# A change to a kernel

A Trainium2 kernel in raw Bass. Each change is traced through the code before it is run; then its result is given, and at the end why.

## The inputs

From the reference program:

~~~python
D_MODEL = 1024
BATCH = 1
SEQ = 512
DEPTH = 1
DEC_BATCH = 8
DEC_SEQ = 4
PAST_LEN = 2048
PAGE_SIZE = 128
MIX_WIDTH = D_MODEL
GROUP_WIDTH = MIX_WIDTH // 4
CONV_W = 4
MOBA_HEADS = 4
MOBA_DH = GROUP_WIDTH // MOBA_HEADS
MOBA_BLOCK = 256
MOBA_TOPK = 3
MOBA_QBLOCK = 128
SSM_HEADS = 4
SSM_HEADDIM = GROUP_WIDTH // SSM_HEADS
SSM_GROUPS = 2
SSM_DSTATE = 128
SSM_CHUNK = 128
SSM_CONV_DIM = GROUP_WIDTH + 2 * SSM_GROUPS * SSM_DSTATE
HGRN_HEADS = 4
HGRN_DK = GROUP_WIDTH // HGRN_HEADS
HGRN_DV = GROUP_WIDTH // HGRN_HEADS
GDN_HEADS = 4
GDN_DK = GROUP_WIDTH // GDN_HEADS
GDN_DV = GROUP_WIDTH // GDN_HEADS
GDN_CONV_DIM = 3 * GROUP_WIDTH
LIN_CHUNK = 64
N_MEM = 256
X_HEADS = 4
X_DH = D_MODEL // X_HEADS
FFN_HIDDEN = -(-8 * D_MODEL // (3 * 256)) * 256
IN_COLS = sum(IN_SIZES)
kernel_name = 'hybrid_moba_ssd_hgrn2_gdn_decoder_step'
~~~

The reference program's inputs, by name, type and shape:

~~~text
x_prompt: float32 [1, 512, 1024]
x_sample: float32 [8, 4, 1024]
mem_prompt: float32 [1, 256, 1024]
cache_moba_k: float32 [1, 160, 128, 4, 64]
cache_moba_v: float32 [1, 160, 128, 4, 64]
page_table: int32 [8, 16]
cache_mem_k: float32 [1, 8, 256, 4, 256]
cache_mem_v: float32 [1, 8, 256, 4, 256]
state_ssm_conv: float32 [1, 8, 3, 768]
state_ssm: float32 [1, 8, 4, 64, 128]
state_hgrn: float32 [1, 8, 4, 64, 64]
state_gdn_conv: float32 [1, 8, 3, 768]
state_gdn: float32 [1, 8, 4, 64, 64]
n_mix_pre: float32 [1, 1024]
n_mix_post: float32 [1, 1024]
w_in: float32 [1, 1024, 3852]
w_out: float32 [1, 1024, 1024]
ssm_conv_w: float32 [1, 4, 768]
ssm_conv_b: float32 [1, 768]
ssm_dt_bias: float32 [1, 4]
ssm_a_log: float32 [1, 4]
ssm_d: float32 [1, 4]
ssm_norm: float32 [1, 256]
hgrn_lb_raw: float32 [1, 256]
hgrn_norm: float32 [1, 64]
gdn_conv_w: float32 [1, 4, 768]
gdn_a_log: float32 [1, 4]
gdn_dt_bias: float32 [1, 4]
gdn_norm: float32 [1, 64]
n_x_pre: float32 [1, 1024]
n_x_post: float32 [1, 1024]
mem_norm: float32 [1, 1024]
w_xq: float32 [1, 1024, 1024]
w_xkv: float32 [1, 1024, 2048]
w_xo: float32 [1, 1024, 1024]
n_f_pre: float32 [1, 1024]
n_f_post: float32 [1, 1024]
w_gu: float32 [1, 1024, 5632]
w_down: float32 [1, 2816, 1024]
~~~

## The kernel

This version passes the check below. Parts that the changes do not touch are left out, as marked.

~~~python
from contextlib import ExitStack
import concourse.bass as bass
from concourse import mybir
F32 = mybir.dt.float32
F32R = mybir.dt.float32r
I32 = mybir.dt.int32
ALU = mybir.AluOpType
ACT = mybir.ActivationFunctionType
AXX = mybir.AxisListType.X
P = 128
D = 1024
KD = D // P
SEQ = 512
NB, TS = 8, 4
NS = NB * TS
T = SEQ + NS
HT = T // 2
GW = D // 4
H = 4
DH = GW // H
PAGE, NPAGE = 128, 16
MOBA_BLOCK = 256
NBLK = PAGE * NPAGE // MOBA_BLOCK
PAST = PAGE * NPAGE
# ... lines 25 to 30 left out
SCALE = DH ** -0.5
XSCALE = XDH ** -0.5
SLOPE = [2.0 ** (-8.0 * (h + 1) / H) for h in range(H)]
C_MQ, C_MK, C_MV, C_Z, C_XBC, C_HQ, C_HF, C_HI, C_HG, C_GQKV, C_GZ = 0, 2, 4, 6, 8, 14, 16, 18, 20, 22, 28
# ... lines 35 to 37 left out
TILES = [(i * P, P, 7) for i in range(SEQ // P)] + [(SEQ, NS, 2)]
# ... lines 39 to 42 left out
def build(nc, a, o):
# ... lines 44 to 47 left out
    def S(name):
        if name not in sems:
            sems[name] = ctx.enter_context(nc.semaphore(name))
        return sems[name]
    with ctx:
        def sb(name, shape, dt=F32):
            return ctx.enter_context(nc.sbuf_tensor(name, shape, dt))
        def sb2(name, shape):
            at = (nc.sbuf_base + 31) // 32 * 32
            return sb(name, shape), nc.alloc_sbuf_tensor_at(name + "_parts", shape, F32R, offset=at)
        XT = sb("XT", [P, KD, T])
        XN, XN_R = sb2("XN", [P, KD * T])
        OM, OM_R = sb2("OM", [P, KD, T])
        PROJ, PROJ_R = sb2("PROJ", [P, NPROJ * T])
        NW, NH, WSZ = 3, 3, 8 * P
        W = sb("W", [P, NW * WSZ])
# ... lines 64 to 70 stand in the diff
        PTAB = sb("PTAB", [1, P], I32)
        PS = [ctx.enter_context(nc.psum_tensor(f"PS{i}", [P, 2, 512], F32)) for i in range(4)]
        def bank(i):
            return PS[i // 2][:, i % 2, :]
        def pair(i):
            return PS[i][:, :, 0:HT]
        def carve(buf, at, *shape):
            n = 1
            for s in shape:
                n *= s
            v = buf[:, at:at + n]
            if len(shape) == 2:
                v = v.rearrange("p (a b) -> p a b", b=shape[1])
            elif len(shape) == 3:
                v = v.rearrange("p (a b c) -> p a b c", b=shape[1], c=shape[2])
            return v
        class Carver:
            def __init__(self, buf, at=0, size=None):
                self.buf, self.at = buf, at
            def __call__(self, *shape):
                v = carve(self.buf, self.at, *shape)
                n = 1
                for s in shape:
                    n *= s
                self.at += n
                assert self.at <= self.buf.shape[1], (self.at, self.buf.shape)
                return v
        proj = PROJ[:, :].rearrange("p (c t) -> p c t", t=T)
        xn = XN[:, :].rearrange("p (c t) -> p c t", t=T)
        c = Carver(CN)
# ... lines 101 to 114 left out
        sm = Carver(SM, NROWS)
# ... lines 116 to 146 left out
        def raw_chunk(n):
            return W[:, n % NW * WSZ:n % NW * WSZ + chunks[n][1] * chunks[n][2]]
        def load_chunks(eng, n0, n1):
            for n in range(n0, n1):
                src, nk, ncol, _, _ = chunks[n]
# ... lines 152 to 156 left out
        def split_hi(s, upto, end=None):
            for n in range(parts_made["hi"], min(upto, len(chunks) if end is None else end)):
                _, nk, ncol, _, _ = chunks[n]
                s.wait_ge(S(f"weights_in{n % NW}"), 16 * (n // NW + 1))
                if n >= NH:
                    s.wait_ge(S(chunks[n - NH][3]), chunks[n - NH][4])
                nc.scalar.activation(W_HI[:, n % NH, 0:nk * ncol], raw_chunk(n), ACT.Copy)\
                    .then_inc(S("weights_hi"), 1)
                parts_made["hi"] = n + 1
        def split_lo(g, upto):
            for n in range(parts_made["lo"], min(upto, len(chunks))):
                _, nk, ncol, _, _ = chunks[n]
                g.wait_ge(S("weights_hi"), n + 1)
                nc.gpsimd.tensor_tensor(W_LO[:, n % NH, 0:nk * ncol], raw_chunk(n),
                                        W_HI[:, n % NH, 0:nk * ncol].bitcast(F32), ALU.subtract).then_inc(S("weights_split"), 1)
                parts_made["lo"] = n + 1
        def weights(pe, n):
            _, nk, ncol, _, _ = chunks[n]
            pe.wait_ge(S("weights_split"), n + 1)
            return [b[:, n % NH, 0:nk * ncol].rearrange("p (k n) -> p k n", n=ncol) for b in (W_HI, W_LO)]
# ... lines 177 to 182 left out
        def tr(out, in_, k):
            return nc.tensor.transpose(out, in_, ident[0:k, 0:k])
# ... lines 185 to 187 left out
        def link(ins, e="v"):
            links[e] += 1
            ins.then_inc(S(chain_name[e]), 1)
            chain_eng[e].wait_ge(S(chain_name[e]), links[e])
        def after(eng, name):
            eng.wait_ge(S("stage_ended"), 3 * (STAGES.index(name) + 1))
        V, A, G = nc.vector, nc.scalar, nc.gpsimd
        cumtok = sm(NT, 8)
        rsq = sb("RSQ", [P, T])
        mp_dist = rsq[:, 0:SEQ]
# ... lines 198 to 207 left out
        rows_t = SC[0:H, 4 * T:8 * T].rearrange("p (c t) -> p c t", t=T)
        rows_d = OM[0:H, 2:4, :]
        rawc = carve(SC, 0, 4, T)
        cw_in = carve(SC, 16 * T, 12, 27)
        cw_out = OM[0:27, 0:3, :].rearrange("p a b -> p (a b)")[:, 0:12 * P]
        m = Carver(SC)
        kvs = m(2 * GW)
        kvtok = m(4, 2 * GW)
        mp_s = m(4, SEQ)
        mp_pt = OM[:, 2:4, 0:SEQ]
# ... lines 218 to 224 stand in the diff
        ms_kown = m(2, NS)
        ms_gate = m(8)
        ms_gt = m(8, 8)
        ms_eq = m(8, 8)
# ... lines 229 to 234 stand in the diff
        ms_qp = m(2, NB, 32)
        ms_o = ms_qp.rearrange("p a b c -> p a (b c)")
        ms_vown = m(2 * P)
        ms_pown = m(P)
        ms_rowtmp = sm(NS)
        mr = sm(1)
        tr_ = sm(1)
        g8 = sm(NB)
        cr = sm(1)
        ltm = sm(8, 8)
        xc = proj[:, C_XBC:C_XBC + 6, :]
# ... lines 246 to 248 left out
        m = Carver(SC, NS)
# ... lines 250 to 258 left out
        s_g = carve(SC, 8528, 2 * P), carve(SC, 8528 + 2 * P, 2 * P)
        s_h0 = carve(XN, 4 * T, NB, 2, P)
        s_dec = sm(2, NB)
        m = Carver(SC)
        h_b = proj[:, C_HF:C_HF + 2, :]
# ... lines 264 to 269 left out
        m = Carver(SC)
# ... lines 271 to 282 left out
        g_norm = XN[0:H, 1216:1216 + T], SC[0:H, 8528:8528 + T]
        m = Carver(XN, 4 * T)
# ... lines 285 to 289 left out
        memt = carve(SC, 0, KD, MEM)
        memn = carve(SC, KD * MEM, KD, MEM)
# ... lines 292 to 295 left out
        m = Carver(SC)
        cx_s = m(4, MEM)
        cx_pt = m(2, 2, SEQ)
# ... lines 299 to 302 left out
        cx_o = carve(SC, 0, 2, D)
        cx_qp = carve(XN, 0, KD, NB, 32)
        cx_slots = [carve(PROJ, 6 * D + KD * T, 2 * D), carve(PROJ, 8 * D + KD * T, 2 * D), carve(SC, 9200 - 2 * D, 2 * D),
# ... lines 306 to 309 left out
        f_g = carve(SC, 14 * T, 2, T)
# ... lines 311 to 314 left out
        def pages_sem(n):
            return S(f"pages{n % NPG}_in"), 64 * (n // NPG + 1)
        def load_pages(eng, quarters):
            for n in quarters:
# ... lines 319 to 322 left out
                m_ = n - NPG
                if 0 <= m_ < 32:
                    eng.wait_ge(S("satt_turned"), 2 * m_ + 2)
                elif m_ >= 32:
# ... lines 327 to 329 left out
                for i in range(4):
                    eng.dma_start(pages[:, n % NPG, i, :],
# ... lines 332 to 334 left out
        def _(sp):
            def ld(dst, src, name):
                sp.dma_start(dst, src).then_inc(S(name), 16)
# ... lines 338 to 366 left out
            load_pages(sp, [n for n in range(NPG) if issuer(n) == "sync"])
            sp.dma_start(s_h0, a["state_ssm"][0].rearrange("b (c e) q n -> (e q) b c n", e=2)).then_inc(S("state_in"), 16)
            sp.wait_ge(S("kv_out"), NT)
            for kv in range(2):
                for i in range(4):
                    ld(o["moba_kp" if kv == 0 else "moba_vp"][0, 0].rearrange("s h d -> s (h d)")[i * P:(i + 1) * P, :],
                       kvtok[:, i, kv * GW:(kv + 1) * GW], "moba_kv_out")
                ld(o["moba_ks" if kv == 0 else "moba_vs"][0].rearrange("b t h d -> (b t) (h d)"),
                   kvs[0:NS, kv * GW:(kv + 1) * GW], "moba_kv_out")
            load_pages(sp, [n for n in range(NPG, 64) if issuer(n) == "sync"])
# ... lines 377 to 447 left out
        def g_prompt_table(g):
# ... lines 449 to 452 left out
            fill(mp_dist, [[-1, SEQ]], 384, 1, ALU.is_ge, NEG).then_inc(S("mp_table"), 1)
        def g_moba_tables(g):
# ... lines 455 to 469 left out
            G.tensor_copy(ms_bias[:, PAST:PAST + NS], ms_bias[:, PAST:PAST + NS].bitcast(I32)).then_inc(S("ms_tables"), 1)
        def tt(out, x, y, op):
            return V.tensor_tensor(out, x, y, op)
        def bc(ap, shape):
            return ap.to_broadcast(shape)
# ... lines 475 to 494 left out
        def root_scalar(s, n):
            SUMS["s"] += 1
            s.wait_ge(S("norm_sum"), SUMS["s"])
            A.activation(rsq[:, 0:n].rearrange("p (j t) -> p j t", j=2), PS[0][:, :, 0:n // 2], ACT.Sqrt,
                         bias=eps, scale=1.0 / D).then_inc(S("norm_root"), 1)
        def scale_vector(v, src, n, gain, dst, add=None, parts=None):
# ... lines 501 to 503 left out
            for k in range(KD):
# ... lines 505 to 509 left out
                else:
                    link(last)
                    tt(add[:, k, :], add[:, k, :], dst[:, k, :], ALU.add).then_inc(S("residual"), 1)
# ... lines 513 to 521 left out
        INPUTS = {
# ... lines 523 to 530 left out
        def part_hi(s, name, k):
            x, hi, _ = INPUTS[name]
# ... lines 533 to 535 left out
        def part_lo(v, name, k):
            x, hi, lo = INPUTS[name]
            v.wait_ge(S("part_hi"), IN_BEFORE[name] + k + 1)
            tt(lo(k), x(k), hi(k).bitcast(F32), ALU.subtract).then_inc(S("part_lo"), 1)
# ... lines 540 to 545 left out
        def operand(name, k, cols):
            _, hi, lo = INPUTS[name]
# ... lines 548 to 593 left out
        def gemm_scalar(s, name, ntile, dst):
            def even(i):
                A.activation(halves(dst(i)), pair(i % 4), ACT.Copy).then_inc(S("gemm_out_s"), 1)
            gemm_loop_scalar(s, name, ntile, even)
        def gemm_vector(v, name, ntile, dst):
            for i in range(1, ntile, 2):
                v.wait_ge(S("gemm_mm"), GEMM_MM[name] + i + 1)
                V.tensor_copy(halves(dst(i)), pair(i % 4)).then_inc(S("gemm_out_v"), 1)
# ... lines 602 to 613 left out
        def params_tensor(pe):
            pe.wait_ge(S("params_in"), 16 * 34)
            tr(bank(2)[:, 0:NROWS], rows_in[0:NROWS, :], NROWS).then_inc(S("turned"), 1)
# ... lines 617 to 632 left out
        def params_scalar(s):
            s.wait_ge(S("turned"), 11)
            scopy(ups[:, :, :, 0:3], bank(4)[:, 0:288].rearrange("p (c b w) -> p c b w", b=NB, w=3)).then_inc(S("turned_out_s"), 1)
# ... lines 636 to 643 left out
        def scopy(o_, i_):
            return A.activation(o_, i_, ACT.Copy)
# ... lines 646 to 685 left out
        def kv_tensor(pe):
            for i, (t0, w, _) in enumerate(TILES):
                for k in range(4):
                    last = tr(bank(i)[0:w, k * P:(k + 1) * P], proj[:, C_MK + k, t0:t0 + w], P)
                last.then_inc(S("kv_turned"), 1)
        def kv_vector(v):
            for i, (t0, w, _) in enumerate(TILES):
                v.wait_ge(S("kv_turned"), i + 1)
                dst = kvtok[:, i, :] if i < 4 else kvs[0:NS, :]
                V.tensor_copy(dst, bank(i)[0:w, :]).then_inc(S("kv_out"), 1)
        def mp_scores(pe, j):
# ... lines 697 to 699 left out
            r = slice((h % 2) * 64, (h % 2) * 64 + 64)
            nk = (i + 1) * P
            mm(bank(j % 2)[:, 0:nk], proj[r, C_MQ + h // 2, i * P:(i + 1) * P], proj[r, C_MK + h // 2, 0:nk], True, True)\
                .then_inc(S("att_scores"), 1)
        def mp_turn(pe, j):
# ... lines 705 to 708 left out
            for k in range(i + 1):
                last = tr(bank(2 + j % 2)[:, k * P:(k + 1) * P], mp_s[:, j % 4, k * P:(k + 1) * P], P)
            last.then_inc(S("att_turned"), 1)
        def mp_pv(pe, j):
# ... lines 713 to 716 left out
            for k in range(i + 1):
                last = mm(bank(4)[(h % 2) * 64:(h % 2) * 64 + 64, (h // 2) * P:(h // 2 + 1) * P],
                          kvtok[:, k, GW + h * DH:GW + (h + 1) * DH], mp_pt[:, j % 2, k * P:(k + 1) * P], k == 0, k == i)
# ... lines 720 to 736 left out
        def moba_prompt_vector(v):
# ... lines 738 to 741 left out
            def first_(j):
# ... lines 743 to 747 left out
                V.scalar_tensor_tensor(mp_s[:, j % 4, 0:nk], bank(j % 2)[:, 0:nk], SCALE / SLOPE[h], mp_dist[:, SEQ - nk:SEQ],
                                       ALU.mult, ALU.add).then_inc(S("mp_biased"), 1)
                v.wait_ge(S("mp_biased"), j + 1)
                link(V.tensor_reduce(mp_stat[:, 0, j:j + 1], mp_s[:, j % 4, 0:nk], AXX, ALU.max, negate=True))
                V.tensor_scalar(mp_stat[:, 0, j:j + 1], mp_stat[:, 0, j:j + 1], SLOPE[h], None, ALU.mult).then_inc(S("att_max"), 1)
            def second(j):
                nk = (j // H + 1) * P
                v.wait_ge(S("att_exp"), j + 1)
                link(V.reciprocal(mp_stat[:, 2, j:j + 1], mp_stat[:, 1, j:j + 1]))
# ... lines 757 to 774 left out
        def moba_prompt_scalar(s):
            yield
            s.wait_ge(S("conv_states_out"), 16 * 4)
            def ex(j):
                nk = (j // H + 1) * P
                s.wait_ge(S("att_max"), j + 1)
                A.activation(mp_s[:, j % 4, 0:nk], mp_s[:, j % 4, 0:nk], ACT.Exp, bias=mp_stat[:, 0, j:j + 1], scale=SLOPE[j % H],
                             accum_out=mp_stat[:, 1, j:j + 1]).then_inc(S("att_exp"), 1)
# ... lines 783 to 794 left out
        def moba_sample_tensor(pe):
            def turn(j):
# ... lines 797 to 801 left out
                for i in range(4):
                    last = tr(bank(5 + j % 2)[:, i * P:(i + 1) * P], pages[:, n % NPG, i, c_ * P:(c_ + 1) * P], P)
                last.then_inc(S("satt_turned"), 1)
            def score(j):
# ... lines 806 to 808 left out
                if j % 16 == 0:
                    pe.wait_ge(S("ms_scores_out"), j // 16 + 1)
# ... lines 811 to 823 left out
                    turn(j)
                yield
            for _ in range(4):
                yield
            pe.wait_ge(S("satt_exp"), 1)
            for i in range(4):
                if i >= 2:
                    pe.wait_ge(S("satt_pt_out"), i - 1)
                for k in range(4):
                    last = tr(bank(5 + i % 2)[:, k * P:(k + 1) * P], ms_s[:, (4 * i + k) * P:(4 * i + k + 1) * P], P)
# ... lines 834 to 840 stand in the diff
                mm(bank(7)[:, e * GW:(e + 1) * GW], ms_pown[0:NS, :], ms_vown[0:NS, :], e == 0, False)
            for n in range(32, 64):
                pg, e = divmod(n - 32, 2)
                pe.wait_ge(*pages_sem(n))
                for g_ in range(4):
                    r = slice(32 * g_, 32 * g_ + 32)
                    last = mm(bank(7)[r, e * GW:(e + 1) * GW], st_all[:, pg, r], pages[:, n % NPG, g_, :], False, pg == NPAGE - 1)
                last.then_inc(S("ms_values_used"), 1)
                yield
            yield
            pe.wait_ge(S("satt_o"), 1)
            pe.wait_ge(S("g_beta"), 6)
            pick = ident.rearrange("p (g e h t) -> p g e h t", e=2, h=H, t=TS)
            for e in range(2):
                for c_ in range(2):
                    for h2 in range(2):
                        last = mm(bank(5)[h2 * 64:h2 * 64 + 64, c_ * NS:(c_ + 1) * NS].rearrange("p (g e t) -> p g e t", e=2, t=TS)[:, :, e, :],
                                  ms_o[:, e, (2 * c_ + h2) * DH:(2 * c_ + h2 + 1) * DH], pick[:, :, e, 2 * c_ + h2, :], True, True)
            last.then_inc(S("satt_pv"), 1)
            yield
            yield
        def moba_rows_vector(v):
            v.wait_ge(S("ms_tables"), 1)
# ... lines 864 to 878 stand in the diff
            for h2 in range(2):
# ... lines 880 to 886 stand in the diff
            for e in range(2):
                last = V.tensor_copy(ms_qp.rearrange("p c (g e) r -> p c g e r", e=2)[:, :, :, e, 16 * e:16 * e + 16],
                                     ms_q.rearrange("p c (g e r) -> p c g e r", e=2, r=16)[:, :, :, e, :])
# ... lines 890 to 901 stand in the diff
            link(tt(ms_eq, gm, gn, ALU.is_equal))
            link(tt(ms_eq, ms_eq, ltm, ALU.mult))
# ... lines 904 to 932 stand in the diff
                    s.wait_ge(S("satt_turned"), j + 1)
                    if j >= 2:
                        s.wait_ge(S("satt_scored"), j - 1)
                    scopy(ms_kt[j % 2], bank(5 + j % 2)).then_inc(S("keys_turned_s"), 1)
                if j >= 2 and (j - 2) % 16 == 15:
                    s.wait_ge(S("satt_scored"), j - 1)
                    q = (j - 2) // 16
                    scopy(ms_s[:, q * 512:(q + 1) * 512], bank(7)).then_inc(S("ms_scores_out"), 1)
                yield
# ... lines 942 to 948 stand in the diff
                scopy(st_all[:, 4 * i:4 * i + 4, :], bank(5 + i % 2).rearrange("p (n k) -> p n k", k=P)).then_inc(S("satt_pt_out"), 1)
                yield
            s.wait_ge(S("satt_pt"), 5)
            scopy(ms_pown[0:NS, :], bank(5)[0:NS, 0:P]).then_inc(S("satt_pt_out"), 1)
            yield
            for _ in range(32 + 3):
                yield
        def rows_vector(v):
            v.wait_ge(S("consts"), 2)
            e, u, d = rows_t[:, 0:2, :], rows_t[:, 2:4, :], rows_d
# ... lines 959 to 969 left out
            link(V.reciprocal(rows[:, 2, :], rows[:, 2, :]))
# ... lines 971 to 980 left out
            link(V.reciprocal(d, d))
# ... lines 982 to 991 left out
        def rows_scalar(s):
            s.wait_ge(S("raw_mm"), 1)
            A.activation(halves(rows[:, 2, :]), PS[3][32:32 + H, :, 0:HT], ACT.Exp, scale=-1.0).then_inc(S("raw_out_s"), 1)
            A.activation(head4[0:H, 4:5], head4[0:H, 0:1], ACT.Exp)
            A.activation(head4[0:H, 6:7], head4[0:H, 2:3], ACT.Exp).then_inc(S("weights_and_rates"), 1)
            yield
            s.wait_ge(S("rows_abs"), 1)
            A.activation(rows_t[:, 0:2, :], rows_t[:, 0:2, :], ACT.Exp, scale=-1.0).then_inc(S("rows_exp"), 1)
# ... lines 1000 to 1010 left out
        def rows_turn_tensor(pe):
# ... lines 1012 to 1015 left out
            for i, (t0, w, _) in enumerate(TILES):
                for m_, kind in enumerate((1, 3)):
                    last = tr(bank(6)[0:w, i * 8 + 4 * m_:i * 8 + 4 * m_ + 4], rows[:, kind, t0:t0 + w], H)
            last.then_inc(S("rows_turned"), 1)
            for c_ in range(12):
                last = tr(bank(c_ // 4)[0:27, (c_ % 4) * P:(c_ % 4 + 1) * P], cw_in[:, c_, :], P)
# ... lines 1022 to 1056 left out
        def unit_scalar(s):
# ... lines 1058 to 1066 left out
            for x in range(2):
                s.wait_ge(S("g_sum"), x + 1)
                for j in range(2):
                    last = A.activation(half(g_norm[x], j), two(5)[j][0:H, :], ACT.Ln, bias=eps[0:H, :])
# ... lines 1071 to 1076 left out
            for x in range(2):
                last = A.activation(g_norm[x], g_norm[x], ACT.Exp, scale=-0.5)
            last.then_inc(S("g_root"), 1)
            yield
            for _ in range(12):
                yield
        def unit_vector(v):
            for _ in range(5):
                yield
            for n in range(6):
# ... lines 1087 to 1089 left out
                for j in range(2):
                    if kind == 0:
                        last = V.scalar_tensor_tensor(half(gq[:, hp, :], j), half(gq[:, hp, :], j), SCALE, two(5)[j], ALU.mult, ALU.mult)
                    elif kind == 1:
# ... lines 1094 to 1100 left out
        def conv_vector(v, c_):
            m_, k = divmod(c_, 6)
            wrow = R_SCW if m_ == 0 else R_GCW
            src, dst = rawc[:, c_ % 4, :], proj[:, (C_XBC if m_ == 0 else C_GQKV) + k, :]
            win_ = ups[:, c_, :, :]
            link(V.tensor_copy(win_[:, :, 3:7], src[:, SEQ:T].rearrange("p (b t) -> p b t", t=TS)))
            V.tensor_copy(cw_in[:, c_, 0:3], src[:, SEQ - 3:SEQ])
            V.tensor_copy(cw_in[:, c_, 3:27].rearrange("p (b w) -> p b w", w=3), win_[:, :, 4:7])
            ds_ = dst[:, SEQ:T].rearrange("p (b t) -> p b t", t=TS)
            wt = [par(wrow + 6 * j + k) for j in range(4)]
            b_ = par(R_SCB + k) if m_ == 0 else 0.0
            V.tensor_scalar(dst[:, 0:SEQ], src[:, 0:SEQ], wt[3], b_, ALU.mult, ALU.add)
# ... lines 1113 to 1135 left out
        def ssm_tensor(pe):
            def pre(i):
                t0, w, _ = TILES[i]
                sl = slice(t0, t0 + w)
# ... lines 1140 to 1221 left out
        def ssm_vector(v):
            def prep_decays(i):
                t0, w, _ = TILES[i]
# ... lines 1225 to 1227 left out
            def prep_products(i):
                t0, w, _ = TILES[i]
                sl = slice(t0, t0 + w)
# ... lines 1231 to 1242 left out
                tt(xd3, tok[0:w, 0:256].rearrange("p (h d) -> p h d", d=DH),
                   bc(dl[0:w, :].rearrange("p (h o) -> p h o", o=1), (w, H, DH)), ALU.mult).then_inc(S("ssm_ready"), 1)
            v.wait_ge(S("moba_kv_out"), 16 * 10)
# ... lines 1246 to 1255 left out
            for i, (t0, w, _) in enumerate(TILES):
                sl = slice(t0, t0 + w)
# ... lines 1258 to 1272 left out
                V.tensor_copy(OM[:, 2:4, sl], bank(1 + q2)[:, 0:2 * w].rearrange("p (c l) -> p c l", l=w)).then_inc(S("ssm_y_out"), 1)
# ... lines 1274 to 1282 left out
                else:
                    tt(s_bm[0:NS].rearrange("p b g n -> p b (g n)"), bc(s_tok[q2][0:NS, 256:512].rearrange("p (o n) -> p o n", o=1), (NS, NB, 256)),
                       bc(ind[0:NS].rearrange("p (b o) -> p b o", o=1), (NS, NB, 256)), ALU.mult).then_inc(S("ssm_bm"), 1)
# ... lines 1286 to 1311 left out
        def ssm_scalar(s):
            def decays(i):
# ... lines 1314 to 1321 left out
                A.activation(M, M, ACT.Exp).then_inc(S("ssm_exp"), 1)
            for c_ in range(2):
                A.activation(proj[:, C_Z + c_, :], proj[:, C_Z + c_, :], ACT.Silu).then_inc(S("ssm_gate"), 1)
# ... lines 1325 to 1329 left out
            for i in range(NT):
# ... lines 1331 to 1334 left out
                else:
                    yield
                    s.wait_ge(S("ssm_final"), 1)
                    A.activation(s_dec, bank(2)[:, 0:16].rearrange("p (c b) -> p c b", b=NB), ACT.Exp).then_inc(S("ssm_dec_exp"), 1)
# ... lines 1339 to 1341 left out
            A.activation(halves(rsq[:, :]), pair(0), ACT.Sqrt, bias=eps, scale=1.0 / GW).then_inc(S("tail_root"), 1)
# ... lines 1343 to 1358 left out
        def tail_prep_scalar(s, run, b2, e1):
            A.activation(e1, b2, ACT.Exp).then_inc(S("tail_eb"), 1)
# ... lines 1361 to 1364 left out
            A.activation(e1, e1, ACT.Exp).then_inc(S("tail_ebd"), 1)
# ... lines 1366 to 1369 left out
        def tail_tensor(pe, run, att, kd, qe, vT, kbg, N):
            gdn = kbg is not None
            def turn(i):
                t0, w, _ = TILES[i]
                sl = slice(t0, t0 + w)
# ... lines 1375 to 1384 left out
            for i, (t0, w, _) in enumerate(TILES):
                sl = slice(t0, t0 + w)
# ... lines 1387 to 1448 left out
        def tail_vector(v, run, gdn, vT, qe, c_out, c_gate, rnorm):
            for i, (t0, w, _) in enumerate(TILES):
                sl = slice(t0, t0 + w)
# ... lines 1452 to 1455 left out
                if gdn and sample:
                    v.wait_ge(S("tail_w"), i)
                    tt(t_rt, vT[:, :, sl], bank(1)[:, 0:2 * w].rearrange("p (c l) -> p c l", l=w), ALU.subtract).then_inc(S("tail_rt"), 1)
# ... lines 1459 to 1518 left out
        def tail_scalar(s, run, qe, c_gate):
            s.wait_ge(S("tail_sum"), run + 2)
            for k in range(2):
                A.activation(halves(qe[:, k, :]), pair(k), ACT.Sqrt, bias=eps, scale=1.0 / DH).then_inc(S("tail_root"), 1)
# ... lines 1523 to 1527 left out
        def gate_scalar(s):
# ... lines 1529 to 1531 left out
            A.activation(h_d, h_d, ACT.Ln, bias=ones[:, 0:1]).then_inc(S("h_ln"), 1)
        def gate_vector(v, step):
# ... lines 1534 to 1541 left out
            else:
                link(V.tensor_scalar(h_k, h_k, 1.0, None, ALU.add))
                V.reciprocal(h_k, h_k).then_inc(S("h_k"), 1)
        def hgrn_vector(v):
# ... lines 1546 to 1548 left out
            for (lo, hi), nt, w, nl in lv_groups():
                def decays(j, n):
# ... lines 1551 to 1556 left out
                    tt(right(h_d), right(h_b), mid, ALU.subtract).then_inc(S("h_diff"), 1)
# ... lines 1558 to 1568 left out
                for j in range(nl):
# ... lines 1570 to 1574 left out
                    for i in range(nt):
                        v.wait_ge(S("h_lv_mm"), m_ + 1)
                        src = bank(m_ % 4)[0:w, 0:nm * w].rearrange("p (h l) -> p h l", l=w)
                        if j == 0:
                            tt(h_store(i, w), src, bc(level, (w, nm, w)), ALU.mult).then_inc(S("h_lv_out"), 1)
                        else:
                            v.wait_ge(S("h_lv_out"), m_ - nt + 1)
                            V.copy_predicated(h_store(i, w), bc(level, (w, nm, w)).bitcast(I32), src).then_inc(S("h_lv_out"), 1)
# ... lines 1583 to 1598 left out
        def hgrn_tensor(pe):
            pe.wait_ge(S("h_k"), 1)
            m_, n = 0, 0
            for (lo, hi), nt, w, nl in lv_groups():
                for j in range(nl):
                    if j:
                        pe.wait_ge(S("h_qk"), n + 1)
                    for i in range(nt):
# ... lines 1607 to 1609 left out
                        for n_ in range(4 if w == P else 2):
                            t_ = 2 * (i // 2) + n_ // 2 if w == P else 0
                            sl = slice(lo + t_ * w, lo + (t_ + 1) * w)
# ... lines 1613 to 1629 left out
        def hgrn_scalar(s):
            n = 0
            for (lo, hi), nt, w, nl in lv_groups():
                for j in range(nl):
                    if j + 1 < nl:
                        s.wait_ge(S("h_diff"), n + 1)
                        A.activation(h_d[:, :, lo:hi], h_d[:, :, lo:hi], ACT.Exp).then_inc(S("h_dec"), 1)
# ... lines 1637 to 1652 left out
        def gdn_vector(v):
# ... lines 1654 to 1669 left out
            for nt, i0, w, nl in ((4, 0, P, 7), (1, 4, NS, 2)):
                id3 = bc(ident[0:w, 0:w].rearrange("p (o l) -> p o l", o=1), (w, H, w))
                b3 = lambda q_: bank(q_)[0:w, 0:H * w].rearrange("p (h l) -> p h l", l=w)
                for j in range(1, nl + 1):
# ... lines 1674 to 1681 left out
                    for i in range(nt):
                        if j == 1:
# ... lines 1684 to 1686 left out
                            tt(gtile(g_T, i0 + i, w), id3, b3(i), ALU.subtract).then_inc(S("g_tn"), 1)
                        else:
# ... lines 1689 to 1692 left out
                            tt(gtile(g_N, i0 + i, w), gtile(g_N, i0 + i, w), b3(b_ + 1), ALU.subtract).then_inc(S("g_tn"), 1)
# ... lines 1694 to 1702 left out
        def gdn_scalar(s):
            for c_ in range(2):
                A.activation(proj[:, C_GZ + c_, :], proj[:, C_GZ + c_, :], ACT.Silu)
            for i, (t0, w, _) in enumerate(TILES):
                s.wait_ge(S("g_m"), i + 1)
                ex = hl(g_p1[:, i % 4, :], w)
                A.activation(ex, ex, ACT.Exp).then_inc(S("g_exp"), 1)
# ... lines 1710 to 1727 left out
        def gdn_tensor(pe):
            for i, (t0, w, _) in enumerate(TILES):
                sl = slice(t0, t0 + w)
# ... lines 1731 to 1824 left out
        def mem_scalar(s):
# ... lines 1826 to 1829 left out
            for n in range(8):
# ... lines 1831 to 1833 left out
                scopy(mkv[:, 0, n * 256:(n + 1) * 256], bank((2 * n) % 4)[:, 0:256]).then_inc(S("kvm_out_s"), 1)
# ... lines 1835 to 1867 left out
        def cross_prompt_vector(v):
# ... lines 1869 to 1876 left out
            def out_(h):
                v.wait_ge(S("att_pv"), 16 + h + 1)
                for ft in range(2):
                    V.tensor_copy(OM[:, 2 * h + ft, 0:SEQ], bank(4 + ft)).then_inc(S("att_out"), 1)
# ... lines 1881 to 1888 left out
        def cross_prompt_scalar(s):
            def ex(j):
# ... lines 1891 to 1893 left out
                A.activation(cx_s[:, j % 4, :], bank(j % 4)[:, 0:MEM], ACT.Exp, bias=cx_stat[:, 0, j:j + 1], scale=XSCALE,
                             accum_out=cx_stat[:, 1, j:j + 1]).then_inc(S("att_exp"), 1)
            ex(0)
            for j in range(16):
# ... lines 1898 to 1903 left out
                scopy(cx_pt[:, h % 2, :, i * P:(i + 1) * P], bank(6 + j % 2)[:, 0:2 * P].rearrange("p (k t) -> p k t", t=P))\
                    .then_inc(S("att_pt"), 1)
        def cross_sample_tensor(pe):
            def turn(q):
# ... lines 1908 to 1912 left out
                for kk in range(2):
                    for i in range(2):
                        last = tr(bank(q % 4)[:, (2 * kk + i) * P:(2 * kk + i + 1) * P],
                                  cx_slot(b)[:, i * D + (2 * x + kk) * P:i * D + (2 * x + kk + 1) * P], P)
                last.then_inc(S("satt_turned"), 1)
            def score(q):
                b, h = divmod(q, 4)
                pe.wait_ge(S("keys_turned_s" if q % 2 == 0 else "keys_turned_v"), (64 if q % 2 == 0 else 0) + q // 2 + 1)
                r = slice(32 * (b // 2), 32 * (b // 2) + 32)
# ... lines 1922 to 1934 left out
            for i in range(2):
                last = tr(bank(1)[:, i * P:(i + 1) * P], cx_ss[:, i * P:(i + 1) * P], P)
            last.then_inc(S("satt_pt"), 1)
            pe.wait_ge(S("satt_pt_out"), 5 + 1)
            for b in range(NB):
                pe.wait_ge(S(f"cx_ring{(8 + b) % 4}_in"), 16 * ((8 + b) // 4 + 1))
                r = slice(32 * (b // 2), 32 * (b // 2) + 32)
# ... lines 1942 to 1946 left out
            pick = ident.rearrange("p (g e h t) -> p g e h t", e=2, h=H, t=TS)
            for e in range(2):
                pe.wait_ge(S("satt_o" if e == 0 else "satt_exp"), 2 if e == 0 else 3)
                for k in range(KD):
                    last = mm(bank(0)[:, k * NS:(k + 1) * NS].rearrange("p (g e t) -> p g e t", e=2, t=TS)[:, :, e, :],
                              cx_o[:, e, k * P:(k + 1) * P], pick[:, :, e, k // 2, :], True, True)
            last.then_inc(S("satt_pv"), 1)
        def cross_sample_vector(v):
# ... lines 1955 to 1960 left out
            link(V.tensor_reduce(cx_stat[:, 0, 0:1], bank(4)[:, 0:MEM], AXX, ALU.max, negate=True))
            V.tensor_scalar(cx_stat[:, 0, 0:1], cx_stat[:, 0, 0:1], XSCALE, None, ALU.mult).then_inc(S("satt_max"), 1)
            v.wait_ge(S("satt_exp"), 1 + 1)
            link(V.reciprocal(cx_stat[:, 2, 0:1], cx_stat[:, 1, 0:1]))
            V.tensor_scalar(cx_ss, cx_ss, cx_stat[:, 2, 0:1], None, ALU.mult).then_inc(S("satt_probs"), 1)
            v.wait_ge(S("satt_pt"), 5 + 1)
            V.tensor_copy(cx_pts, bank(1)[:, 0:256].rearrange("p (i r) -> p i r", r=P)).then_inc(S("satt_pt_out"), 1)
            v.wait_ge(S("satt_pv"), 1 + NB)
            V.tensor_copy(cx_o[:, 0, :].rearrange("p (j n) -> p j n", j=2), PS[1][:, :, :]).then_inc(S("satt_o"), 1)
            v.wait_ge(S("satt_pv"), 1 + NB + 1)
            V.tensor_copy(OM[:, :, SEQ:T], bank(0)[:, 0:KD * NS].rearrange("p (k t) -> p k t", t=NS))
        def cross_sample_scalar(s):
            for q in range(0, 32, 2):
# ... lines 1974 to 1976 left out
                scopy(cx_kt[:, q % 4, :], bank(q % 4)).then_inc(S("keys_turned_s"), 1)
            s.wait_ge(S("satt_max"), 1 + 1)
            A.activation(cx_ss, bank(4)[:, 0:MEM], ACT.Exp, bias=cx_stat[:, 0, 0:1], scale=XSCALE,
                         accum_out=cx_stat[:, 1, 0:1]).then_inc(S("satt_exp"), 1)
            s.wait_ge(S("satt_pv"), 1 + NB)
            link(scopy(cx_o[:, 1, 0:512], bank(5)), "s")
            scopy(cx_o[:, 1, 512:1024], bank(6)).then_inc(S("satt_exp"), 1)
        def ff_tensor(pe):
            for t in range(KF):
                for gu in range(2):
# ... lines 1987 to 1990 left out
                    for k in range(KD):
                        if job == 0:
                            pe.wait_ge(S("part_lo"), IN_BEFORE["wgu"] + k + 1)
                        for j in range(2):
                            last = mm3(PS[job % 4][:, j, 0:HT], (wh[:, k, :], wl[:, k, :]),
                                       operand("wgu", k, slice(j * HT, (j + 1) * HT)), k == 0, k == KD - 1)
                    last.then_inc(S("ff_mm"), 1)
        def ff_scalar(s):
            for t in range(KF):
# ... lines 2000 to 2003 left out
                split_hi(s, first["wgu"] + 2 * t + 1 + NH)
# ... lines 2005 to 2007 left out
                split_hi(s, first["wgu"] + 2 * t + 2 + NH)
# ... lines 2009 to 2018 left out
        def result_tensor(pe):
            for job in range(10):
                i, hf = divmod(job, 2)
                t0, w, _ = TILES[i]
                if job >= 8:
                    pe.wait_ge(S("turned_out_v" if job % 2 == 0 else "turned_out_s"), (6 if job % 2 == 0 else 5) + 1)
                for k in range(4):
                    last = tr(bank(job % 8)[0:w, k * P:(k + 1) * P], XT[:, 4 * hf + k, t0:t0 + w], P)
# ... lines 2027 to 2038 left out
                f()
            eng.drain().then_inc(S("stage_ended"), 1)
        def mixer_lane(eng, prompt, ssm, hgrn):
            yield from prompt
            eng.drain().then_inc(S("stage_ended"), 1)
            yield
            after(eng, "moba_prompt")
            yield from ssm
            eng.drain().then_inc(S("stage_ended"), 1)
            yield
# ... lines 2049 to 2057 stand in the diff
                next(steps[lane])
            for lane in "mpu":
                assert next(steps[lane], None) is None
        xq_dst = lambda i: xq[:, i, :]
        nsq = carve(SC, 0, KD, T)
        @block.tensor
        def _(pe):
            stage(pe, "inputs", lambda: inputs_tensor(pe))
            stage(pe, "win", lambda: norm_tensor(pe, OM, T), lambda: params_tensor(pe), lambda: win_tensor(pe))
            stage(pe, "moba_prompt", lambda: lanes(mixer_lane(pe, moba_prompt_tensor(pe), ssm_tensor(pe), hgrn_tensor(pe)), moba_sample_tensor(pe), unit_tensor(pe)))
# ... lines 2068 to 2086 left out
        def _(v):
# ... lines 2088 to 2112 left out
        def _(s):
            stage(s, "inputs", lambda: inputs_evac("s", s, scopy, "turned_out_s", 1))
            stage(s, "win", lambda: squares_scalar(s, XT, OM), lambda: root_scalar(s, T),
                  lambda: small_hi(s), lambda: params_scalar(s), lambda: split_hi(s, 1),
                  lambda: parts_scalar(s, "win"), lambda: split_hi(s, NH), lambda: win_scalar(s))
# ... lines 2118 to 2139 left out
            stage(s, "result", lambda: result_evac(s, scopy, "turned_out_s", 1))
        @block.gpsimd
        def _(g):
            def st(dst, src, name):
                g.dma_start(dst, src).then_inc(S(name), 16)
# ... lines 2145 to 2154 left out
            load_pages(g, [n for n in range(NPG) if issuer(n) == "gpsimd"])
            g_moba_tables(g)
            load_pages(g, [n for n in range(NPG, 64) if issuer(n) == "gpsimd"])
            for run, n_ in enumerate(("hgrn", "gdn")):
# ... lines 2159 to 2162 left out
                split_lo(g, first["wkv"] + NH if run == 0 else first["wout"] + NH)
# ... lines 2164 to 2168 left out
            split_lo(g, first["wxo"] + NH)
            after(g, "wout")
            link(G.memset(cx_qp, 0.0), "g")
            for k in range(KD):
                for e in range(2):
                    at = 16 * e + 4 * (k // 2)
                    last = G.tensor_copy(cx_qp[:, k, :, at:at + TS].rearrange("p (g e) t -> p g e t", e=2)[:, :, e, :],
                                         xq[:, k, SEQ:T].rearrange("p (g e t) -> p g e t", e=2, t=TS)[:, :, e, :])
# ... lines 2177 to 2185 left out
            g.wait_ge(S("moba_kv_out"), 16 * 10)
# ... lines 2187 to 2221 left out
~~~

## The check

Each version is built for the chip and then run in the instruction-level simulator with its race detector on. The run must end, and the outputs must be finite and agree with the reference within bounds. A version can fail by a data race, a semaphore race, a deadlock, NaN or inf, wrong values, a read of memory that it has not written, or a refusal by the build. The simulator fills memory that was never written with NaN and refuses most reads of bytes that still belong to an earlier tile.

## Change 1, to the kernel above

~~~diff
--- before.py
+++ after.py
@@ -64,7 +64,7 @@
         at_hi = (nc.sbuf_base + 31) // 32 * 32
         W_HI = sb("W_HI", [P, NH, WSZ], F32R)
         W_LO = sb("W_LO", [P, NH, WSZ], F32R)
-        WS = nc.alloc_sbuf_tensor_at("W_scratch", [P, 2 * NH * WSZ + NS], F32, offset=at_hi)
+        WS = nc.alloc_sbuf_tensor_at("W_scratch", [P, 2 * NH * WSZ], F32, offset=at_hi)
         SC, SC_R = sb2("SC", [P, 9200])
         CN = sb("CN", [P, 2900])
         SM = sb("SM", [P, 400])
@@ -218,7 +218,7 @@
         mp_stat = m(3, 16)
         NPG = 4
         pages = carve(WS, 0, NPG, 4, 2 * P)
-        ms_s = carve(WS, NPG * 4 * 2 * P, PAST + NS)
+        ms_s = carve(WS, NPG * 4 * 2 * P, PAST)
         ms_bias = carve(XN, 0, PAST + NS)
         m = Carver(SC, 8048)
         ms_q = m(2, P)
@@ -229,6 +229,11 @@
         ms_rank = m(8)
         ms_sel = m(8)
         ms_stat = m(4)
+        m = Carver(SC, 9080)
+        ms_own = m(NS)
+        ms_top = m(8)
+        ms_shift = m(8)
+        ms_sums = m(9)
         st_all = carve(PROJ, 0, NPAGE, P)
         ms_kt = [carve(PROJ, 4 * T + 512 * i, 512) for i in range(2)]
         m = Carver(W, 4 * T)
@@ -834,7 +839,7 @@
                 last.then_inc(S("satt_pt"), 1)
                 yield
             pe.wait_ge(S("satt_pt_out"), 3)
-            tr(bank(5)[0:NS, 0:P], ms_s[:, PAST:PAST + NS], P).then_inc(S("satt_pt"), 1)
+            tr(bank(5)[0:NS, 0:P], ms_own, P).then_inc(S("satt_pt"), 1)
             yield
             pe.wait_ge(S("satt_pt_out"), 5)
             for e in range(2):
@@ -864,15 +869,15 @@
             sg = ms_grp
             link(V.reduce_sum(mr, sg[:, 32:64], AXX))
             link(V.reduce_sum(tr_, sg[:, 64:96], AXX))
-            link(V.tensor_scalar(ms_bias[:, 0:PAST + NS], ms_bias[:, 0:PAST + NS], tr_, None, ALU.subtract))
             own = ms_bias[:, PAST:PAST + NS]
             ok = ms_rowtmp
-            link(V.tensor_scalar(ok, own, 0.0, None, ALU.is_le))
+            link(V.tensor_scalar(ok, own, tr_, None, ALU.is_le))
             link(tt(ok.rearrange("p (b t) -> p b t", t=TS), ok.rearrange("p (b t) -> p b t", t=TS),
                     bc(g8.rearrange("p (b t) -> p b t", t=1), (P, NB, TS)), ALU.mult))
             link(V.tensor_scalar(ok, ok, -1.0, -NEG, ALU.add, ALU.mult))
-            link(V.tensor_scalar(ms_bias[:, 0:PAST + NS], ms_bias[:, 0:PAST + NS], mr, None, ALU.mult))
-            link(tt(own, own, ok, ALU.add))
+            link(V.scalar_tensor_tensor(ok, own, mr, ok, ALU.mult, ALU.add))
+            v.wait_ge(S("ms_scores_out"), 1)
+            link(tt(ms_own, ms_own, ok, ALU.add))
         def moba_queries_vector(v):
             link(V.memset(ms_q, 0.0))
             link(V.memset(ms_qp, 0.0))
@@ -880,7 +885,7 @@
                 for c_ in range(2):
                     r = slice(h2 * 64, h2 * 64 + 64)
                     dst = ms_q[r, c_, :].rearrange("p (b g t) -> p b g t", g=4, t=TS)[:, :, 2 * c_ + h2, :]
-                    last = V.tensor_copy(dst, proj[r, C_MQ + c_, SEQ:T].rearrange("p (b t) -> p b t", t=TS))
+                    last = V.tensor_scalar(dst, proj[r, C_MQ + c_, SEQ:T].rearrange("p (b t) -> p b t", t=TS), SCALE, None, ALU.mult)
             link(last)
             V.tensor_copy(ms_kown, proj[:, C_MK:C_MK + 2, SEQ:T])
             V.tensor_copy(ms_vown[0:NS, :], kvs[0:NS, GW:2 * GW])
@@ -890,12 +895,20 @@
             last.then_inc(S("ms_q"), 1)
         def moba_sample_vector(v):
             yield
-            for _ in range(66):
-                yield
-            moba_rows_vector(v)
-            v.wait_ge(S("ms_scores_out"), 5)
-            s3 = ms_s[:, 0:PAST].rearrange("p (n k) -> p n k", k=MOBA_BLOCK)
-            link(V.tensor_reduce(ms_gate, s3, AXX, ALU.add))
+            s3 = ms_s.rearrange("p (n k) -> p n k", k=MOBA_BLOCK)
+            for j in range(69):
+                q, x = (j - 3) // 16 - 1, (j - 3) % 16
+                if j == 8:
+                    moba_rows_vector(v)
+                if q >= 0 and x == 0:
+                    v.wait_ge(S("ms_scores_out"), q + 2)
+                    link(V.tensor_reduce(ms_gate[:, 2 * q:2 * q + 2], s3[:, 2 * q:2 * q + 2, :], AXX, ALU.add))
+                elif q >= 0 and x == 1:
+                    sl = slice(q * 512, (q + 1) * 512)
+                    link(V.scalar_tensor_tensor(ms_s[:, sl], ms_bias[:, sl], mr, ms_s[:, sl], ALU.mult, ALU.add))
+                elif q >= 0 and x == 2:
+                    link(V.tensor_reduce(ms_top[:, 2 * q:2 * q + 2], s3[:, 2 * q:2 * q + 2, :], AXX, ALU.max))
+                yield
             gm = bc(ms_gate.rearrange("p (o m) -> p o m", o=1), (P, 8, 8))
             gn = bc(ms_gate.rearrange("p (n o) -> p n o", o=1), (P, 8, 8))
             link(tt(ms_gt, gm, gn, ALU.is_gt))
@@ -904,29 +917,28 @@
             link(tt(ms_gt, ms_gt, ms_eq, ALU.add))
             link(V.tensor_reduce(ms_rank, ms_gt, AXX, ALU.add))
             link(V.tensor_scalar(ms_sel, ms_rank, 2.5, NEG, ALU.is_gt, ALU.mult))
-            yield
-            link(V.scalar_tensor_tensor(ms_s[:, :], ms_s[:, :], SCALE, ms_bias[:, :], ALU.mult, ALU.add))
-            yield
-            link(tt(s3, s3, bc(ms_sel.rearrange("p (n o) -> p n o", o=1), (P, 8, MOBA_BLOCK)), ALU.add))
-            yield
-            V.tensor_reduce(ms_stat[:, 0:1], ms_s[:, :], AXX, ALU.max, negate=True).then_inc(S("satt_max"), 1)
+            link(tt(ms_top, ms_top, ms_sel, ALU.add))
+            link(V.tensor_reduce(ms_stat[:, 0:1], ms_top, AXX, ALU.max))
+            link(V.tensor_reduce(ms_stat[:, 1:2], ms_own, AXX, ALU.max))
+            link(V.tensor_reduce(ms_stat[:, 2:3], ms_stat[:, 0:2], AXX, ALU.max, negate=True))
+            V.tensor_scalar(ms_shift, ms_sel, ms_stat[:, 2:3], None, ALU.add).then_inc(S("satt_max"), 1)
             yield
             for _ in range(5 + 32):
                 yield
             v.wait_ge(S("satt_exp"), 1)
-            link(V.reciprocal(ms_stat[:, 2:3], ms_stat[:, 1:2]))
+            link(V.tensor_reduce(ms_stat[:, 0:1], ms_sums, AXX, ALU.add))
+            link(V.reciprocal(ms_stat[:, 3:4], ms_stat[:, 0:1]))
             v.wait_ge(S("ms_values_used"), 32)
-            link(V.tensor_scalar(ms_o[:, 0, :], bank(7)[:, 0:GW], ms_stat[:, 2:3], None, ALU.mult))
-            V.tensor_scalar(ms_o[:, 1, :], bank(7)[:, GW:2 * GW], ms_stat[:, 2:3], None, ALU.mult).then_inc(S("satt_o"), 1)
+            link(V.tensor_scalar(ms_o[:, 0, :], bank(7)[:, 0:GW], ms_stat[:, 3:4], None, ALU.mult))
+            V.tensor_scalar(ms_o[:, 1, :], bank(7)[:, GW:2 * GW], ms_stat[:, 3:4], None, ALU.mult).then_inc(S("satt_o"), 1)
             yield
             yield
             v.wait_ge(S("satt_pv"), 1)
             V.tensor_copy(OM[:, 0:2, SEQ:T], bank(5)[:, 0:2 * NS].rearrange("p (c t) -> p c t", t=NS))
             yield
         def moba_sample_scalar(s):
-            s.wait_ge(S("moba_kv_out"), 16 * 10)
             s.wait_ge(S("satt_rows"), 1)
-            scopy(ms_s[:, PAST:PAST + NS], bank(7)[:, 0:NS]).then_inc(S("ms_scores_out"), 1)
+            scopy(ms_own, bank(7)[:, 0:NS]).then_inc(S("ms_scores_out"), 1)
             yield
             for j in range(66):
                 if j < 64:
@@ -942,7 +954,10 @@
             for _ in range(3):
                 yield
             s.wait_ge(S("satt_max"), 1)
-            A.activation(ms_s[:, :], ms_s[:, :], ACT.Exp, bias=ms_stat[:, 0:1], accum_out=ms_stat[:, 1:2]).then_inc(S("satt_exp"), 1)
+            for n in range(8):
+                sl = slice(n * MOBA_BLOCK, (n + 1) * MOBA_BLOCK)
+                A.activation(ms_s[:, sl], ms_s[:, sl], ACT.Exp, bias=ms_shift[:, n:n + 1], accum_out=ms_sums[:, n:n + 1])
+            A.activation(ms_own, ms_own, ACT.Exp, bias=ms_stat[:, 2:3], accum_out=ms_sums[:, 8:9]).then_inc(S("satt_exp"), 1)
             yield
             for i in range(4):
                 s.wait_ge(S("satt_pt"), i + 1)
@@ -2049,9 +2064,9 @@
             after(eng, "ssm")
             yield from hgrn
         LANES = "m".join(["", "ppppp"] + ["pp", "pp", "ppp", "pp"] * 4 + ["ppp", "pppp"]
-                         + ["ppp"] * 3 + ["pp"] * 5 + ["p"] * 9 + ["pp"] * 3
-                         + ["pp"] * 2 + ["ppu"] * 6 + ["pu"] * 3
-                         + ["ppu", "ppu"] + ["pu"] * 3 + ["u"] * 3 + ["p", "p", "p", ""]) + "m"
+                         + ["ppp"] * 3 + ["pp"] * 5 + ["p"] * 12
+                         + ["p"] * 2 + ["ppu"] * 2 + ["pu"] * 7
+                         + ["ppu"] * 6 + ["pu"] * 2 + ["pp", "p", "p", "p"]) + "m"
         def lanes(main, pages_, unit):
             steps = {"m": main, "p": pages_, "u": unit}
             for lane in LANES:
~~~

### Trace

1. The hunks, in order.
   - `WS` shrinks from 6176 to 6144 columns.
   - `ms_s` shrinks to `PAST` = 2048 columns.
   - New `Carver(SC, 9080)`: `ms_own`, `ms_top`, `ms_shift`, `ms_sums`.
   - The own-key transpose into bank 5 reads `ms_own`.
   - `moba_rows_vector` drops the in-place rescaling of `ms_bias` and adds a wait on `ms_scores_out` 1.
   - `ms_q` is written with `SCALE` folded in.
   - `moba_sample_vector` becomes a 69-trip loop doing per-quarter gate, bias and maximum; then rank, `ms_top`, `ms_shift`, `satt_max`; the denominator comes from `ms_sums`.
   - `moba_sample_scalar` loses its `moba_kv_out` wait, copies bank 7 to `ms_own`, and splits the exponential into 8 + 1 activations.
   - `LANES` is rearranged.

2. Sizes. `WS` holds 2·3·1024 = 6144 columns. `ms_s` starts at 4·4·256 = 4096 and ends at 6144, so it fits exactly. `ms_own` is SC 9080–9112, `ms_top` 9112–9120, `ms_shift` 9120–9128, `ms_sums` 9128–9137, all below 9200. Printed neighbours: `ms_stat` ends at 8524, `s_g` at 9040, `g_norm[1]` at 8528+544 = 9072, `cw_in` at 8704+324 = 9028. None reaches 9080. `cx_slots` covers 7152–9200 but belongs to the cross stage; its load lines are left out.

3. Removed wait. `s.wait_ge(S("moba_kv_out"), 16 * 10)` guarded the old tail of `ms_s`, which lay on SC 0–32, that is on `kvs`. `ms_own` no longer touches `kvs`. Could ssm on ScalarE have leaned on that wait? `ssm_vector` has its own `v.wait_ge(S("moba_kv_out"), 16 * 10)`, and the in-place `A.activation(M, M, ACT.Exp)` acts on existing data. Some lines of `ssm_scalar` are left out, so this stays open but has no printed failure.

4. Lane counts. Yields in the vector generator: 1 + 69 + 1 + 37 + 2 + 1 = 111. Scalar: 1 + 66 + 3 + 1 + 4 + 1 + 35 = 111. New `LANES` p-count: 5 + 36 + 7 + 9 + 10 + 12 + 2 + 4 + 7 + 12 + 2 + 5 = 111. u-count is 2 + 7 + 6 + 2 = 17, as in the old string (6 + 3 + 2 + 3 + 3), with the first u in entry 43 of 63 both times. The generators and the string agree.

5. Units against banks 5 and 6. The first u follows p step 83. The `ms_pown` copy out of bank 5 is p step 76, and the final pv into bank 5 is step 110, after the last u at step 106. `g_norm[0]` on XN 1216–1760 overlies `ms_bias`, but scalar passes `satt_max`, which follows every `ms_bias` read. That overlap is ordered.

6. Rows moved to j = 8. `v.wait_ge(S("ms_tables"), 1)` now sits at p step 10. GpSimd calls `g_moba_tables(g)` before its later page loads; the inner waits are left out. `v.wait_ge(S("ms_scores_out"), 1)` is met by the scalar's first copy into `ms_own`. Algebra: dropping `tr_` removes a per-row constant from both past and own terms, and `own <= tr_` equals the old test after subtraction. `SCALE` = 0.125 reaches past and own scores through `ms_q`, so ranks are unchanged.

7. The quarter loop by hand, with `q, x = (j - 3) // 16 - 1, (j - 3) % 16`.
   - j = 0: q = −2. j = 18: q = −1. Neither does quarter work.
   - j = 19: q = 0, x = 0, waits `ms_scores_out` 2 and writes gate columns 0–1. j = 20 biases columns 0–512. j = 21 writes `ms_top[:, 0:2]`.
   - q = 1 runs at j = 35, 36, 37. q = 2 runs at j = 51, 52, 53, with `ms_top[:, 4:6]` written at 53.
   - q = 3: j = 67 waits `ms_scores_out` 5 and writes gate columns 6–7. j = 68 biases columns 1536–2048. x = 2 would need j = 69.

8. Does `for j in range(69):` reach 69? Its last value is 68. The branch `ms_top[:, 2 * q:2 * q + 2]` with q = 3 is never emitted, so `ms_top[:, 6:8]`, SC columns 9118 and 9119, receives no write under that name. Code after the loop does not fill it either: the next use is `link(tt(ms_top, ms_top, ms_sel, ALU.add))`, which reads all eight columns.

9. Might another name have put finite data there? The printed users of SC before this point end at or below 9072, and `cx_slots` come later. Early-stage carvings in the omitted lines cannot be excluded. If the bytes are untouched, the add reads never-written memory, which is NaN. `V.tensor_reduce(ms_stat[:, 0:1], ms_top, AXX, ALU.max)` reads those columns next, ahead of the negated maximum, `ms_shift`, and every exponential. With finite stale data the softmax shift would be harmless in most cases, since `ms_own` also enters the maximum.

10. Remaining places. `ms_sums` columns 0–7 come from the eight activations and column 8 from the last, which increments `satt_exp`; ScalarE is strict FIFO, per the Trainium skill's PSUM page, and the increment rides on the last producer. `ms_stat[:, 2:3]` is linked before `ms_shift`; columns 0 and 3 are rewritten only after `satt_exp`. New operands are SBUF fp32 with `[P, 1]` scalars, which are legal. Tensor transposes wait on `satt_exp`, so `ms_own` is complete when turned.

11. Weighing. The missing j = 69 trip is fixed at build time and appears on every schedule. The unordered `kvs` possibility is only conjecture from unseen lines. The forecast is that the `ms_top` add meets SC columns 9118–9119 unwritten, seen as an uninitialised read. The uncertainty is whether an unseen earlier stage filled those columns, and whether the report names the read or the NaN.

Verdict before the run: it reads memory that it has not written, or goes out of bounds (chance of passing: 10 in 100).

### Result

The version read memory that it had not written, or went out of bounds.

~~~text
RuntimeError: Attempt to read data for sbuf tensor SC (id: 17) accessed memory that's partially uninitialized
~~~

## Trying a fix

Step 8 already found this fault. The message names SC, and "partially" fits the `ms_top` add: six of its eight columns are written. The last quarter's maximum must be supplied. Placed after the loop it adds no yield, whereas `range(70)` would break the 111 steps of `LANES`.

~~~diff
--- before.py
+++ after.py
@@ -918,4 +918,5 @@
             link(V.tensor_reduce(ms_rank, ms_gt, AXX, ALU.add))
             link(V.tensor_scalar(ms_sel, ms_rank, 2.5, NEG, ALU.is_gt, ALU.mult))
+            link(V.tensor_reduce(ms_top[:, 6:8], s3[:, 6:8, :], AXX, ALU.max))
             link(tt(ms_top, ms_top, ms_sel, ALU.add))
             link(V.tensor_reduce(ms_stat[:, 0:1], ms_top, AXX, ALU.max))
~~~

The new reduction fills `ms_top[:, 6:8]` from the columns biased at j = 68, whose `link` orders them before it, and its own `link` orders it before the add. It takes no space, semaphore or yield, so the lane counts stand. What remains is a fault hidden by the first, chiefly the removed `moba_kv_out` wait on ScalarE, or an omitted carving that uses SC from 9080 on. Neither has printed support, so passing is likely. Chance of passing: 86 in 100.

The patched version passed the check.

The run confirms that the two unwritten columns were the fault; the patched version was not run on a chip. The patch cures it: the last quarter's maximum is now computed from its biased scores. It gives up only the uniform loop form, since that reduction stands after the loop, in the lane step in which the body of a trip j = 69 would have run. The code shows no other place to mend. The removed `moba_kv_out` wait passed with the rest, which proves it in no other setting.

## Why change 1 failed

The deciding rule is the check's own: most reads must follow a write of those bytes, and must not find them still belonging to an earlier tile. Before the change one `V.tensor_reduce` over `ms_s[:, :]` took the maximum of the whole row, so no table of partial maxima had to be complete. On a chip (not run) leftover bytes would enter the maximum through `ms_stat[:, 0:1]` and hence every exponential's bias. A leftover huge value could spoil the sample attention, and the last quarter's own maximum would be ignored.

The trace in hindsight. The forecast was right, by the real cause, and step 8 decided it. The failing run settles step 9's doubt: no left-out earlier stage had filled the whole of that range. Steps 3 and 6 rest partly on left-out lines, in `ssm_scalar` and inside `g_moba_tables`. The patched version also runs without the `moba_kv_out` wait and with the early call of `moba_rows_vector`, and the simulator found no fault there. Step 10's reliance on ScalarE order for `ms_sums` also stands unchanged in the patched version; its chip behaviour is not run.

To carry over. When a whole-buffer operation is split into staged pieces inside a shifted loop, compute the trip number of the last piece's last stage and compare it with the loop's final index, then check that the later whole-buffer read finds every column written.
